# A change to a kernel

A Trainium2 kernel in raw Bass. Each change is traced through the code before it is run; then its result is given, and at the end why.

## The inputs

From the reference program:

~~~python
D_MODEL = 1024
BATCH = 1
SEQ = 256
DEPTH = 2
F32 = jnp.float32
DN_ALPHA = (2.0 * DEPTH) ** 0.25
DN_BETA = (8.0 * DEPTH) ** -0.25
LN_EPS = 1e-5
A_WIDTH = D_MODEL // 2
A_HEADS = 4
A_VDIM = A_WIDTH // A_HEADS
A_QKDIM = A_VDIM // 2
A_COLS = 3 * A_WIDTH
A_QBLOCK = 128
A_NORM_EPS = 1e-5
B_WIDTH = D_MODEL // 2
B_HEAD = 64
B_HEADS = B_WIDTH // B_HEAD
B_LORA_W = 64
B_LORA_A = 64
B_LORA_G = 128
B_COLS = 3 * B_WIDTH + B_LORA_W + B_LORA_A + B_LORA_G
B_SPLITS = (B_WIDTH, 2 * B_WIDTH, 3 * B_WIDTH, 3 * B_WIDTH + B_LORA_W, 3 * B_WIDTH + B_LORA_W + B_LORA_A)
B_LNX_EPS = 64e-5
C_DK = 128
C_DV = 128
C_KHEADS = D_MODEL // 128
C_VHEADS = 2 * C_KHEADS
C_QK_W = C_KHEADS * C_DK
C_V_W = C_VHEADS * C_DV
C_QKV_W = 2 * C_QK_W + C_V_W
C_COLS = C_QKV_W + C_V_W + 2 * C_VHEADS
C_SPLITS = (C_QKV_W, C_QKV_W + C_V_W, C_QKV_W + C_V_W + C_VHEADS)
C_CONV = 4
C_CHUNK = 64
C_NORM_EPS = 1e-6
N_EXPERTS = 64
TOP_K = 8
N_GROUPS = 8
TOPK_GROUPS = 4
ROUTE_SCALE = 2.5
~~~

The reference program's inputs, by name, type and shape:

~~~text
x: float32 [1, 256, 1024]
l0_w_in: float32 [1024, 3328]
l0_a_lambda: float32 [4, 64]
l0_a_norm_g: float32 [128]
l0_b_mix: float32 [1792]
l0_b_w0: float32 [512]
l0_b_w2: float32 [64, 512]
l0_b_a0: float32 [512]
l0_b_a2: float32 [64, 512]
l0_b_g2: float32 [128, 512]
l0_b_k_k: float32 [512]
l0_b_k_a: float32 [512]
l0_b_r_k: float32 [512]
l0_b_lnx_g: float32 [512]
l0_b_lnx_b: float32 [512]
l0_w_out: float32 [1024, 1024]
l0_ln1_g: float32 [1024]
l0_ln1_b: float32 [1024]
l0_router_w: float32 [1024, 64]
l0_router_b: float32 [64]
l0_exp_gate: float32 [64, 1024, 256]
l0_exp_up: float32 [64, 1024, 256]
l0_exp_down: float32 [64, 256, 1024]
l0_sh_gate: float32 [1024, 256]
l0_sh_up: float32 [1024, 256]
l0_sh_down: float32 [256, 1024]
l0_ln2_g: float32 [1024]
l0_ln2_b: float32 [1024]
l1_w_in: float32 [1024, 6176]
l1_conv_w: float32 [4, 4096]
l1_a_log: float32 [16]
l1_dt_bias: float32 [16]
l1_norm_g: float32 [128]
l1_w_out: float32 [2048, 1024]
l1_ln1_g: float32 [1024]
l1_ln1_b: float32 [1024]
l1_router_w: float32 [1024, 64]
l1_router_b: float32 [64]
l1_exp_gate: float32 [64, 1024, 256]
l1_exp_up: float32 [64, 1024, 256]
l1_exp_down: float32 [64, 256, 1024]
l1_sh_gate: float32 [1024, 256]
l1_sh_up: float32 [1024, 256]
l1_sh_down: float32 [256, 1024]
l1_ln2_g: float32 [1024]
l1_ln2_b: float32 [1024]
~~~

## The kernel

This version passes the check below. Parts that the changes do not touch are left out, as marked.

~~~python
# ... lines 1 to 5 stand in the diff
F32 = mybir.dt.float32
F32R = mybir.dt.float32r
I32 = mybir.dt.int32
ALU = mybir.AluOpType
ACT = mybir.ActivationFunctionType
AX = mybir.AxisListType.X
P = 128
SEQ, D = 256, 1024
TT = SEQ // P
KT = D // P
# ... lines 16 to 27 left out
RING = 4
WIDE = 4096
NARROW = 2048
CH = WIDE // KT
C_ID, C_STRICT, C_INCL, C_ONES, C_TRIU = 0, 128, 256, 384, 512
# ... lines 33 to 35 left out
C_SEG = C_HALF + P
C_LOW = C_SEG + P
C_IOTA = C_LOW + P
C_G8 = C_IOTA + SLOTS
# ... lines 40 to 46 stand in the diff
    f = np.arange(P)[None, :]
    same = (p // 64) == (f // 64)
    c = np.zeros((P, C_END), np.float32)
    c[:, C_ID:C_ID + P] = p == f
    c[:, C_STRICT:C_STRICT + P] = same & (p < f)
    c[:, C_INCL:C_INCL + P] = same & (p <= f)
    c[:, C_ONES:C_ONES + P] = 1.0
# ... lines 54 to 71 left out
class Sems(dict):
# ... lines 73 to 75 left out
    def __missing__(self, name):
        self[name] = self.ctx.enter_context(self.nc.semaphore(name))
        return self[name]
def spread(ap, axis, shape):
    return ap.unsqueeze(axis).broadcast_to(shape)
def build_program(nc, a, out, stages=("M0", "E0", "M1", "E1")):
    with ExitStack() as ctx:
# ... lines 83 to 91 stand in the diff
        lnb = sb("ln_bias", [P, D])
# ... lines 93 to 105 stand in the diff
        def cm(col, n=P):
            return cst[:, col:col + n]
        def area(at, *dims, base=arena):
            n = int(np.prod(dims))
            v = base[:, at:at + n]
            names = "abcd"[:len(dims)]
            if len(dims) == 1:
                return v
            return v.rearrange(f"p ({' '.join(names)}) -> p {' '.join(names)}", **dict(zip(names, dims)))
# ... lines 115 to 150 left out
        wide_at, narrow_at = {}, {}
        nw = nn = 0
        for st in stages:
# ... lines 154 to 162 left out
        ROOT = {name: n + 1 for n, name in enumerate(x for st in stages for x in roots.get(st, []) + ["ln_" + st])}
        def inv_root(act, t, name):
            act.wait_ge(S["square_ready"], ROOT[name])
            nc.scalar.activation(t, t, ACT.Ln).then_inc(S["root_ready"], 1)
            act.wait_ge(S["root_ready"], 2 * ROOT[name] - 1)
            nc.scalar.activation(t, t, ACT.Exp, scale=-0.5).then_inc(S["root_ready"], 1)
        def w_load(n):
# ... lines 170 to 175 stand in the diff
        raw = area(0, 14, SEQ + 1)
# ... lines 177 to 196 stand in the diff
        ncols = area(small + 418, 8)
        lam2 = area(small + 426, 2)
        lam = area(small + 428, 1)
        smax = area(small + 429, 2, 4)
        ssum = area(small + 437, 2, 4)
        arms = area(small + 445, 4)
        bonus = area(small + 449, TT, 8)
# ... lines 204 to 211 left out
        N = [area(1024 * i, 4, SEQ, base=nflat) for i in range(8)]
# ... lines 213 to 226 left out
        def wv(n, w):
            return wide[:, n % RING, 0:KT * w].rearrange("p (k c) -> p k c", k=KT)
        def unit0(h):
            return (h % 2) * 4 + h // 2
        def m0_loads(sp, wide_chunk):
            w_in = a["l0_w_in"].rearrange("(p k) c -> p k c", k=KT)
            n = wide_at["M0"]
            for c in range(7):
                wide_chunk(n + c, w_in[:, :, c * CH:min((c + 1) * CH, 3328)])
            w_out = a["l0_w_out"].rearrange("(p k) c -> p k c", k=KT)
            for c in range(2):
# ... lines 238 to 243 stand in the diff
                           ).then_inc(S["mixer_in"], 16)
            pool.dma_start(ang, a["l0_a_norm_g"].partition_broadcast(P)).then_inc(S["mixer_in"], 16)
            pool.dma_start(lora[0:64, :], a["l0_b_w2"]).then_inc(S["mixer_in"], 16)
            pool.dma_start(lora[64:128, :], a["l0_b_a2"]).then_inc(S["mixer_in"], 16)
# ... lines 248 to 253 stand in the diff
        def solve_pool(pool, s, AT):
            pool.wait_ge(S["AT_ready"], s + 1)
            for lv in range(LEVELS):
                for b in range(4):
# ... lines 258 to 261 left out
                    nc.gpsimd.tensor_tensor(QT_of(s)[:, 4 * b:4 * b + 4, :], AT[:, 4 * b:4 * b + 4, 0:P],
                                            spread(cm(C_LVL + lv * P), 1, [P, 4, P]), ALU.mult).then_inc(S["QT_ready"], 1)
# ... lines 264 to 303 left out
        def solve_dve(dve, v, s):
# ... lines 305 to 313 left out
            for lv in range(1, LEVELS):
                for b in range(4):
                    blk = slice(4 * b, 4 * b + 4)
                    if lv < LEVELS - 1:
                        dve.wait_ge(S["XQX_done"], 16 * s + 4 * (lv - 1) + b + 1)
                        dve.wait_ge(S["X_ready"], 20 * s + 4 * (lv - 1) + b + 1)
                        v.tensor_tensor(X[:, blk, :], X[:, blk, :], ps[:, 4 + 2 * (b % 2), :].rearrange("p (u c) -> p u c", u=4),
                                        ALU.subtract).then_inc(S["X_ready"], 1)
                    dve.wait_ge(S["XQXT_done"], 20 * s + 4 * (lv - 1) + b + 1)
                    dve.wait_ge(S["XT_ready"], 24 * s + 4 * (lv - 1) + b + 1)
                    v.tensor_tensor(XT[:, blk, :], XT[:, blk, :], ps[:, 5 + 2 * (b % 2), :].rearrange("p (u c) -> p u c", u=4),
                                    ALU.subtract).then_inc(S["XT_ready"], 1)
        def m0_pe(pe):
# ... lines 327 to 349 stand in the diff
                    for c in range(2):
                        r = slice(64 * c, 64 * c + 64)
                        bank, col = (4 + 2 * c + h // 2, (h % 2) * kw) if qb else (4 + c, h * kw)
                        last = mm(ps[:, bank, col:col + kw], qkT[r, h, qb * P:(qb + 1) * P], qkT[r, 4 + h, 0:kw],
# ... lines 354 to 374 left out
            pe.wait_ge(S["unit_out"], 6)
# ... lines 376 to 389 left out
            pe.wait_ge(S["mixer_in"], M0_IN)
# ... lines 391 to 487 left out
            for b in range(4):
                tt, half = divmod(b, 2)
# ... lines 490 to 493 left out
            for h in range(2):
                n = base + 7 + h
                pe.wait_ge(*w_load(n))
                for tt in range(TT):
                    for kt in range(KT):
                        last = mm(ps[:, 2 * tt + h, :], xT[:, kt, tt * P:(tt + 1) * P], wv(n, CH)[:, kt, :],
                                  start=(kt == 0), stop=(kt == KT - 1))
                last.then_inc(S["wide_used"], 1)
                if h == 0:
                    continue
        def m0_act(act):
# ... lines 505 to 512 stand in the diff
                elif u < 6:
                    nc.scalar.copy(vA[:, :, (u - 4) * 256:(u - 3) * 256], src).then_inc(S["unit_out"], 1)
                else:
                    nc.scalar.copy(raw[:, 2 * (u - 6):2 * (u - 6) + 2, 1:SEQ + 1], src).then_inc(S["unit_out"], 1)
            def softmax_exp(qb):
                act.wait_ge(S["shifted"], 2 - qb)
                kw = (qb + 1) * P
                A_(sc[:, :, :, 0:kw], sc[:, :, :, 0:kw], ACT.Exp).then_inc(S["probs_ready"], 1)
# ... lines 521 to 523 left out
            A_(lam2, lam2, ACT.Exp).then_inc(S["scalar_step"], 1)
# ... lines 525 to 535 left out
            A_(mixT[0:64, 12, :], mixT[0:64, 12, :], ACT.Tanh).then_inc(S["scalar_step"], 1)
            A_(mixT[:, 13, :], mixT[:, 13, :], ACT.Exp, scale=-1.0).then_inc(S["scalar_step"], 1)
            act.wait_ge(S["vector_step"], STEP["ncols_ready"])
            for r in range(2):
                act.wait_ge(S["lora_done"], r + 1)
                for t in range(4):
                    A_(N[2 * r][:, t, :], ps[:, 4 + 2 * r + t // 2, (t % 2) * SEQ:(t % 2 + 1) * SEQ], ACT.Exp,
                       bias=ncols[:, 4 * r + t:4 * r + t + 1], scale=-1.0).then_inc(S["decay_exp"], 1)
            act.wait_ge(S["tensor_step"], STEP["g_done"])
            nc.scalar.copy(g_tm, ps[:, 0:2, :]).then_inc(S["scalar_step"], 1)
            inv_root(act, N[7], "kk")
            act.wait_ge(S["vector_step"], STEP["cum_ready"])
            A_(N[0], N[0], ACT.Exp, scale=-EM).then_inc(S["decays"], 1)
            A_(N[5], N[1], ACT.Exp, scale=-EM).then_inc(S["decays"], 1)
            act.wait_ge(S["decays"], 2)
            A_(N[1], N[1], ACT.Exp, scale=EM).then_inc(S["decays"], 1)
            act.wait_ge(S["tensor_step"], STEP["bonus_done"])
            nc.scalar.copy(bonus, ps[:, 4, 0:16].rearrange("p (t h) -> p t h", t=TT)).then_inc(S["scalar_step"], 1)
            for q in range(4):
                act.wait_ge(S["factors_turned"], 2 * q + 1)
                nc.scalar.copy(tm4[:, q, 0, :], ps[:, 2 * q, :]).then_inc(S["tm_a"], 1)
            act.wait_ge(S["tensor_step"], STEP["bv_done"])
            nc.scalar.copy(BV, ps[:, 0:2, :]).then_inc(S["scalar_step"], 1)
            solve_act(act, 0)
            act.wait_ge(S["tensor_step"], STEP["xk_done"])
            nc.scalar.copy(XKT, ps[:, 2:4, :].rearrange("p a (t c) -> p a t c", t=4)).then_inc(S["scalar_step"], 1)
# ... lines 562 to 566 left out
        def m0_dve(dve, v, link):
            ts_, tt_, stt = v.tensor_scalar, v.tensor_tensor, v.scalar_tensor_tensor
            def bc(c0, n=4):
                return spread(cols[:, c0:c0 + n], 2, [P, n, SEQ])
            def mix_unit(u):
                i = 2 * (u - 6)
                dve.wait_ge(S["unit_out"], u + 1)
# ... lines 574 to 602 left out
            def softmax_b(qb):
# ... lines 604 to 612 left out
                tt_(attn[:, :, 0:kw], sc[:, 0, :, 0:kw], sc[:, 1, :, 0:kw], ALU.subtract).then_inc(S["attn_ready"], 1)
            def attnT_out(qb):
                dve.wait_ge(S["attn_turned"], 2 - qb)
                if qb:
                    v.tensor_copy(attnT, ps[:, 6:8, :].rearrange("p b (h k c) -> p (b h) k c", h=2, k=2)).then_inc(S["attnT_ready"], 1)
# ... lines 618 to 681 left out
            tt_(N[6], N[6], bc(30), ALU.mult).then_inc(S["vector_step"], 1)
# ... lines 683 to 690 left out
            tt_(gammaT, N[4], N[1], ALU.mult).then_inc(S["vector_step"], 1)
            for q in range(4):
                dve.wait_ge(S["factors_turned"], 2 * q + 2)
                dve.wait_ge(S["tm_a"], q + 1)
                v.tensor_copy(tm4[:, q, 1, :], ps[:, 2 * q + 1, :]).then_inc(S["tm_ready"], 2)
# ... lines 696 to 739 left out
            ts_(gvar, gvar, 1.0 / 64, 64e-5, ALU.mult, ALU.add).then_inc(S["square_ready"], 1)
# ... lines 741 to 749 left out
            tt_(y_tok[:, :, 512:1024], Y2, g_tm, ALU.mult).then_inc(S["rwkv_out"], 1)
# ... lines 751 to 754 left out
            dve.wait_ge(S["wide_used"], RING + wide_at["M0"] + 9)
        M1_UNITS, VH, KH = 24, 16, 8
        qkF = area(0, 16, SEQ)
        yT16 = area(0, 16, SEQ)
        k_tm = area(4096, TT, KH, P)
# ... lines 760 to 763 left out
        craw = area(16384, 2, 2, SEQ + 4)
# ... lines 765 to 768 left out
        w_ba = area(0, KT, 32, base=lngf)
        ong = area(256, P, base=lngf)
        alog = area(384, VH, base=lngf)
        dtb = area(400, VH, base=lngf)
        beta = area(416, TT, VH, base=lngf)
        xa = area(448, TT, VH, base=lngf)
        ab = area(480, TT, VH, base=lngf)
        gg = area(512, TT, VH, base=lngf)
        gcs = area(544, TT, VH, base=lngf)
        eg = area(576, TT, VH, base=lngf)
        kd = area(608, TT, VH, base=lngf)
        bg = area(640, TT, VH, base=lngf)
        glb = area(672, 4, VH, base=lngf)
        wflat = wide[:, :, :].rearrange("p a b -> p (a b)")
        X1, XT1, T11, QT1, AT1, vb, kbg, Ed = (area(2048 * i, VH, P, base=wflat) for i in range(8))
# ... lines 784 to 789 stand in the diff
            w_in = a["l1_w_in"].rearrange("(p k) c -> p k c", k=KT)
            n = wide_at["M1"]
            for c in range(12):
                wide_chunk(n + c, w_in[:, :, c * CH:(c + 1) * CH])
            w_out = a["l1_w_out"].rearrange("(p k) c -> p k c", k=16)
            sp.wait_ge(S["uw_out"], 4)
            for c in range(4):
# ... lines 797 to 802 stand in the diff
            pool.dma_start(ccols, a["l1_conv_cols"].rearrange("p (t j) -> p t j", j=4)).then_inc(S["mixer_in"], 16)
            pool.dma_start(ong, a["l1_norm_g"].partition_broadcast(P)).then_inc(S["mixer_in"], 16)
# ... lines 805 to 812 stand in the diff
                for b in range(4):
                    TTg(Dr[:, 4 * b:4 * b + 4, :], spread(cm(C_SEG), 1, [P, 4, P]),
                        spread(gg[:, r, 4 * b:4 * b + 4], 2, [P, 4, P]), ALU.mult).then_inc(S["seg_ready"], 1)
                kk = spread(k_tm[:, r], 2, [P, KH, 2, P])
                pool.wait_ge(S["k_tm_ready"], 4)
                TTg(kbg.rearrange("p (h r) c -> p h r c", r=2), kk,
# ... lines 819 to 821 left out
                TTg(kdec.rearrange("p (h r) c -> p h r c", r=2), kk,
                    spread(kd[:, r, :].rearrange("p (h r) -> p h r", r=2), 3, [P, KH, 2, P]), ALU.mult).then_inc(S["kdec_ready"], 1)
                solve_pool(pool, SOLVE1 + r, AT1)
            pool.wait_ge(S["gdn_out"], 2)
        def m1_pe(pe):
# ... lines 827 to 859 stand in the diff
                        for hf in range(2):
                            for o in range(2):
                                c = 2 * tt + hf
                                last = mm(ps[64 * o:64 * o + 64, 7, (4 + c) * VH:(5 + c) * VH],
                                          cst[:, C_HALF + 64 * hf:C_HALF + 64 * hf + 64], gg[:, tt, :], start=True, stop=True)
# ... lines 865 to 874 left out
                if 10 <= u < 14:
                    b = u - 10
                    pe.wait_ge(S["sq_ready"], b + 1)
                    if b:
                        pe.wait_ge(S["square_ready"], ROOT[f"qk{b - 1}"])
# ... lines 880 to 886 stand in the diff
                    pe.wait_ge(S["qk_normed"], 3 + b)
                    if b:
                        pe.wait_ge(S["k_tm_ready"], 2)
                    for tt in range(TT):
                        for t in range(4):
                            last = tr(ps[:, 6 + tt, t * P:(t + 1) * P], qkF[:, 8 + 4 * b + t, tt * P:(tt + 1) * P], ident)
                        last.then_inc(S["k_turned"], 1)
            for r in range(2):
                tok = slice(r * P, (r + 1) * P)
                for b in range(4):
                    pe.wait_ge(S["seg_ready"], 4 * r + b + 1)
                    if r == 0:
                        pe.wait_ge(S["unit_out"], U0 + M1_UNITS)
# ... lines 900 to 903 left out
                if r == 0:
                    pe.wait_ge(S["k_tm_ready"], 4)
# ... lines 906 to 973 left out
            for j in range(4):
                n = base + 12 + j
                pe.wait_ge(*w_load(n))
                w4 = wide[:, n % RING, :].rearrange("p (k c) -> p k c", k=4)
                for tt in range(TT):
                    for h in range(2):
                        for k in range(4):
                            last = mm(ps[:, 2 * tt + h, :], yT16[:, 4 * j + k, tt * P:(tt + 1) * P], w4[:, k, h * 512:(h + 1) * 512],
                                      start=(j == 0 and k == 0), stop=(j == 3 and k == 3))
# ... lines 983 to 996 stand in the diff
                A_(dst, cacc[:, u % 2], ACT.Silu).then_inc(S["conv_act"], 1)
            def v_unit(u):
                act.wait_ge(S["v_turned"], u - 7)
# ... lines 1000 to 1013 stand in the diff
                    A_(z_tm[:, :, 2 * (u - 16):2 * (u - 16) + 2, :], ps[:, u % 4, :].rearrange("p (a b c) -> p a b c", a=TT, b=2),
                       ACT.Silu).then_inc(S["unit_out"], 1)
                if 1 <= u <= 16:
# ... lines 1017 to 1031 stand in the diff
                    A_(Ed[:, 4 * b:4 * b + 4, :], ps[:, b, :].rearrange("p (u c) -> p u c", u=4), ACT.Exp).then_inc(S["seg_exp"], 1)
                for b in range(4):
                    act.wait_ge(S["at_turned"], 4 * r + b + 1)
                    if r:
                        act.wait_ge(S["av_done"], 8)
                    nc.scalar.copy(aT_[:, 4 * b:4 * b + 4, :], ps[:, 4 + b, :].rearrange("p (u c) -> p u c", u=4)).then_inc(S["aT_out"], 1)
                solve_act(act, SOLVE1 + r)
                act.wait_ge(S["w1_done"], 4 * r + 4)
                nc.scalar.copy(wT, ps[:, 4:8, :].rearrange("p b (u c) -> p (b u) c", u=4)).then_inc(S["uw_out"], 1)
                inv_root(act, o_ms[:, r, :], f"gdn{r}")
            for i in (0, 2, 4, 6):
                tt, q = divmod(i, 4)
                act.wait_ge(S["outs_turned"], B4 + i + 1)
                nc.scalar.copy(yT16[:, 4 * q:4 * q + 4, tt * P:(tt + 1) * P], ps[:, i, :].rearrange("p (k t) -> p k t", k=4)
# ... lines 1046 to 1065 stand in the diff
                    dve.wait_ge(S["conv_act"], u - 1)
                elif u >= 10:
                    dve.wait_ge(S["v_turned"], u - 9)
                for j in range(4):
                    for t in range(2):
                        w = ccols[:, 2 * u + t, j:j + 1]
                        src = craw[:, u % 2, t, j:j + SEQ]
                        dst = cacc[:, u % 2, t, :]
                        if j == 0:
                            last = ts_(dst, src, w, None, ALU.mult)
                        else:
                            last = stt(out=dst, in0=src, scalar=w, in1=dst, op0=ALU.mult, op1=ALU.add)
# ... lines 1078 to 1109 stand in the diff
                    v.tensor_copy(k_tm[:, tt, 4 * b:4 * b + 4, :], ps[:, 6 + tt, :].rearrange("p (t c) -> p t c", t=4)
                                  ).then_inc(S["k_tm_ready"], 1)
            dve.wait_ge(S["qk_normed"], 4)
            dve.wait_ge(S["v_turned"], 8)
            dve.wait_ge(S["unit_out"], U0 + M1_UNITS)
            v.memset(St, 0.0).then_inc(S["state_ready"], 1)
# ... lines 1116 to 1123 stand in the diff
                    dve.wait_ge(S["seg_exp"], 4 * r + b + 1)
                    link(tt_(Ed[:, blk, :], Ed[:, blk, :], spread(cm(C_LOW), 1, [P, 4, P]), ALU.mult))
                dve.wait_ge(S["kkqk_done"], 2 * r + 2)
                for b in range(4):
                    blk = slice(4 * b, 4 * b + 4)
# ... lines 1129 to 1132 left out
                    tt_(A1[:, blk, :], A1[:, blk, :], spread(beta[:, r, blk], 2, [P, 4, P]), ALU.mult).then_inc(S["A_ready"], 1)
# ... lines 1134 to 1140 left out
                tt_(vb, v_tm[:, r], spread(beta[:, r, :], 2, [P, VH, P]), ALU.mult).then_inc(S["vb_ready"], 1)
# ... lines 1142 to 1147 left out
                for hf in range(2):
# ... lines 1149 to 1152 left out
                    for b in range(4):
                        blk = slice(4 * b, 4 * b + 4)
                        dve.wait_ge(S["wS_done"], 4 * c + b + 1)
                        tt_(vnew[rows, blk, :], u_[rows, blk, :], bank(b), ALU.subtract).then_inc(S["vnew_ready"], 1)
# ... lines 1157 to 1174 left out
                ts_(o_ms[:, r, :], o_ms[:, r, :], 1.0 / P, 1e-6, ALU.mult, ALU.add).then_inc(S["square_ready"], 1)
# ... lines 1176 to 1178 left out
                tt_(o, o, spread(o_ms[:, r, :], 2, [P, VH, P]), ALU.mult).then_inc(S["gdn_out"], 1)
# ... lines 1180 to 1184 left out
            dve.wait_ge(S["wide_used"], RING + wide_at["M1"] + 16)
# ... lines 1186 to 1192 left out
        def _(sp):
            sp.dma_start(x_tok[:, :, :], a["x"][0].rearrange("(t p) d -> p t d", p=P)).then_inc(S["x_in"], 16)
            sp.dma_start(cst[:, :], a["constants"]).then_inc(S["const_in"], 16)
            def wide_chunk(n, src):
                sp.wait_ge(S["wide_used"], n + 1)
                nk, w = src.shape[1:]
                dst = wide[:, n % RING, 0:nk * w].rearrange("p (k c) -> p k c", k=nk)
                for k0, k1 in ((0, nk // 4), (nk // 4, nk // 2), (nk // 2, nk)):
                    sp.dma_start(dst[:, k0:k1, :], src[:, k0:k1, :]).then_inc(w_load(n)[0], 16)
# ... lines 1202 to 1275 left out
        def _(pe):
            mm = nc.tensor.matmul
            def turn_x(i):
# ... lines 1279 to 1283 left out
                for b in range(4):
                    tt, half = divmod(b, 2)
                    for k in range(4):
                        kt = 4 * half + k
# ... lines 1288 to 1299 left out
            def expert_loop(o, iters, base, wide0, narrow0, k):
                q = S
                with pe.Fori(0, iters) as it:
                    pe.wait_ge(q[o + "onehot_ready"], it + (base + k + 1))
                    gather(o)
                    for p in range(2):
                        for e in range(2):
                            n = wide0 + 2 * p + e
                            pe.wait_ge(q[f"{o}wide_loaded{n % RING}"], it * 48 + 48 * (n // RING + 1))
                        for kt in range(KT):
                            if p == 0 and kt % 2 == 0:
                                pe.wait_ge(q[o + ("gathered_lo" if kt < 4 else "gathered_hi")], it * 2 + (2 * base + kt % 4 // 2 + 1))
                            for e in range(2):
                                last = mm(ps[64 * e:64 * e + 64, 4 + p, :], hTe[:, p, kt, 64 * e:64 * e + 64],
                                          gu_view((wide0 + 2 * p + e) % RING, kt), start=(kt == 0), stop=(kt == KT - 1))
                                if kt == KT - 1:
                                    last.then_inc(q[o + ("wide_used" if e == 0 else "gate_up_done")], 1)
                                if (p, kt, e) == (1, 0, 0):
                                    last.then_inc(q[o + "wide_used"], 1)
# ... lines 1319 to 1325 left out
                    for p in range(2):
                        def turn_pair(p):
                            pe.wait_ge(q[o + "act_ready"], it * 2 + (2 * base + p + 1))
                            for j in range(2):
                                t = nc.tensor.transpose(ps[:, 4 + p, j * P:(1 + j) * P], act_tok[:, p, j::2], ident)
                                if (p, j) == (0, 0):
                                    t.then_inc(q[o + "wide_used"], 1)
# ... lines 1333 to 1336 left out
                        for e in range(2):
                            n = narrow0 + 2 * p + e
                            pe.wait_ge(q[f"{o}narrow_loaded{n % RING}"], it * 16 + 16 * (n // RING + 1))
# ... lines 1340 to 1363 left out
            pe.sem_inc(S["wide_used"], RING)
            pe.sem_inc(S["narrow_used"], RING)
            for i, st in enumerate(stages):
                turn_x(i)
                pe.wait_ge(S["xT_ready"], 4 * (i + 1))
# ... lines 1369 to 1379 left out
                pe.wait_ge(*w_load(n))
# ... lines 1381 to 1391 left out
                mm(ps[:, 5, 2 * NE:3 * NE], cm(C_ONES), sel[:, 1, :], start=False, stop=True).then_inc(S["ranks_done"], 1)
                pe.wait_ge(S["shared_act"], k + 1)
                pe.wait_ge(*n_load(m))
                for tt in range(TT):
                    for h in range(2):
                        for j in range(2):
# ... lines 1398 to 1400 left out
                            if (tt, h, j) == (1, 1, 0):
                                last.then_inc(S["wide_used"], 1)
# ... lines 1403 to 1407 left out
                with pe.If(many > SLOTS):
                    o = "over_"
                    pe.sem_inc(S[o + "wide_used"], RING)
                    pe.sem_inc(S[o + "narrow_used"], RING)
                    expert_loop(o, O_ITERS, 0, 0, 0, 0)
# ... lines 1413 to 1418 stand in the diff
                    nc.scalar.copy(xT[:, 4 * half:4 * half + 4, tt * P:(tt + 1) * P],
                                   ps[:, 4 + b, :].rearrange("p (k t) -> p k t", k=4)).then_inc(S["xT_ready"], 1)
            def expert_loop(o, iters, base):
                with act.Fori(0, iters) as it:
                    for b in range(2):
                        act.wait_ge(S[o + "gathered"], it * 4 + (4 * base + b + 1))
                        nc.scalar.copy(hTe[:, :, 2 * b:2 * b + 2, :].rearrange("p q k s -> p k q s"),
# ... lines 1426 to 1453 left out
        def _(dve):
            v = nc.vector
            order = [0]
            def link(ins):
                order[0] += 1
# ... lines 1459 to 1464 stand in the diff
                    v.tensor_copy(xT[:, 4 * half:4 * half + 4, tt * P:(tt + 1) * P],
                                  ps[:, 4 + b, :].rearrange("p (k t) -> p k t", k=4)).then_inc(S["xT_ready"], 1)
            def layer_norm(i):
                for tt in range(TT):
# ... lines 1469 to 1477 left out
                v.tensor_scalar(rstd[:, :], mv[:, :, 1], LN_EPS, None, ALU.add).then_inc(S["square_ready"], 1)
                dve.wait_ge(S["root_ready"], 2 * ROOT["ln_" + stages[i]])
# ... lines 1480 to 1495 left out
            def expert_loop(o, iters, base, col0, k):
                one_hots(o, col0)
                gated(o, col0, base + k + 1)
                with dve.Fori(0, iters) as it:
# ... lines 1500 to 1518 left out
                    def y_out(p, h):
                        dve.wait_ge(S[o + "y_lo"], it * 4 + (4 * base + 2 * p + h + 1))
                        v.tensor_tensor(y_parts[:, p, 1, h * 512:(h + 1) * 512], ps[:, 6 + h, :],
                                        y_parts[:, p, 0, h * 512:(h + 1) * 512].bitcast(F32), ALU.subtract).then_inc(S[o + "y_hi"], 1)
# ... lines 1523 to 1617 left out
~~~

## The check

Each version is built for the chip and then run in the instruction-level simulator with its race detector on. The run must end, and the outputs must be finite and agree with the reference within bounds. A version can fail by a data race, a semaphore race, a deadlock, NaN or inf, wrong values, a read of memory that it has not written, or a refusal by the build. The simulator fills memory that was never written with NaN and refuses most reads of bytes that still belong to an earlier tile.

## Change 1, to the kernel above

~~~diff
--- before.py
+++ after.py
@@ -1,5 +1,5 @@
 import math
-from contextlib import ExitStack
+from contextlib import ExitStack, contextmanager
 import numpy as np
 import concourse.bass as bass
 from concourse import mybir
@@ -40,7 +40,9 @@
 C_HEAD = C_G8 + NG * NG
 C_END = C_HEAD + 32
 SLOPES = [2.0 ** (-8.0 * (i + 1) / 4) for i in range(4)]
-MIX_ARENA = 20000
+MIX_ARENA = 20016
+XL1_AT = 14336
+XL0_AT, XL0B_AT = 7184, 18448
 N_M = {"M0": 9, "M1": 16}
 def constants():
     p = np.arange(P)[:, None]
@@ -83,9 +85,22 @@
         S = Sems(nc, ctx)
         def sb(name, shape, dt=F32):
             return ctx.enter_context(nc.sbuf_tensor(name, shape, dt))
+        under = []
+        @contextmanager
+        def aliases():
+            with ExitStack() as stack:
+                under.append(stack)
+                yield
+                under.pop()
+        def rounded(name, *dims, dt=F32R):
+            return under[-1].enter_context(nc.sbuf_tensor(name, [P, *dims], dt))
         wide = sb("wide_ring", [P, RING, WIDE])
+        with aliases():
+            w_parts = rounded("w_parts", 2, 2, KT, 256)
         narrow = sb("narrow_ring", [P, RING, NARROW])
         x_tok = sb("x_tok", [P, TT, D])
+        with aliases():
+            xT_hi = rounded("xT_high", KT, SEQ)
         xT = sb("xT", [P, KT, SEQ])
         cst = sb("constants_sb", [P, C_END])
         lng = sb("ln_gain", [P, D])
@@ -93,13 +108,19 @@
         stats = sb("ln_stats", [P, TT, 2, 6])
         mv = sb("ln_mean_var", [P, TT, 2])
         rstd = sb("ln_rstd", [P, TT])
-        with ExitStack() as under:
-            def rounded(name, *dims):
-                return under.enter_context(nc.sbuf_tensor(name, [P, *dims], F32R))
+        with aliases():
             h_parts = rounded("h_parts", TT, 2, KT, P)
             oh = rounded("one_hots", TT, EPI, SLOTS)
             ohT = rounded("one_hots_turned", 2, SEQ)
             y_parts = rounded("y_parts", 2, 2, D)
+        with aliases():
+            rounded("below_xT_low_1", XL1_AT, dt=F32)
+            xT_lo1 = rounded("xT_low_1", KT, SEQ)
+        with aliases():
+            rounded("below_xT_low_0a", XL0_AT, dt=F32)
+            xT_lo0a = rounded("xT_low_0a", KT // 2, SEQ)
+            rounded("below_xT_low_0b", XL0B_AT - XL0_AT - KT // 2 * SEQ, dt=F32)
+            xT_lo0b = rounded("xT_low_0b", KT // 2, SEQ)
         arena = sb("arena", [P, MIX_ARENA])
         ps = ctx.enter_context(nc.psum_tensor("ps", [P, 8, 512], F32))
         ident = cst[:, C_ID:C_ID + P]
@@ -170,6 +191,51 @@
             return S[f"wide_loaded{n % RING}"], 48 * (n // RING + 1)
         def n_load(n):
             return S[f"narrow_loaded{n % RING}"], 16 * (n // RING + 1)
+        mixers = [st for st in stages if st[0] == "M"]
+        W0 = {st: 13 * mixers.index(st) for st in mixers}
+        X0 = {st: 4 * mixers.index(st) for st in mixers}
+        UNITS = {"M0": 13, "M1": 24}
+        def x_low(st, kt):
+            if st == "M1":
+                return xT_lo1[:, kt]
+            return (xT_lo0a if kt < 4 else xT_lo0b)[:, kt % 4]
+        def x_low4(st, half):
+            if st == "M1":
+                return xT_lo1[:, 4 * half:4 * half + 4]
+            return (xT_lo0b if half else xT_lo0a)[:, :]
+        def unit_weights(st, u):
+            n = wide_at[st] + u // 2
+            w = 256 if (st, u) == ("M0", 12) else CH
+            return n, wide[:, n % RING, 0:KT * w].rearrange("p (k c) -> p k c", k=KT)[:, :, (u % 2) * 256:(u % 2) * 256 + 256]
+        def split_high(act, st, u):
+            n, w = unit_weights(st, u)
+            act.wait_ge(*w_load(n))
+            if u >= 2:
+                act.wait_ge(S["unit_done"], W0[st] + u - 1)
+            nc.scalar.copy(w_parts[:, u % 2, 0], w).then_inc(S["w_high"], 1)
+        def split_low(eng, ns, st, u):
+            n, w = unit_weights(st, u)
+            eng.wait_ge(S["w_high"], W0[st] + u + 1)
+            ns.tensor_tensor(w_parts[:, u % 2, 1], w, w_parts[:, u % 2, 0].bitcast(F32), ALU.subtract).then_inc(S[f"w_low{u % 2}"], 1)
+        def project(pe, st, u, token_major):
+            pe.wait_ge(S["w_high"], W0[st] + u + 1)
+            if u >= 4:
+                pe.wait_ge(S["unit_out"], W0[st] + u - 3)
+            wp = w_parts[:, u % 2]
+            for half in range(2):
+                tok = slice(half * P, (half + 1) * P)
+                for n in range(3 * KT):
+                    kt, part = (n // 2, n % 2) if n < 2 * KT else (n - 2 * KT, 0)
+                    wt = wp[:, 0 if n < 2 * KT else 1, kt]
+                    xt = x_low(st, kt) if part else xT_hi[:, kt]
+                    if (half, n) == (0, 2 * KT):
+                        before = (W0[st] + 1 - u % 2) // 2
+                        pe.wait_ge(S[f"w_low{u % 2}"], before + u // 2 + 1)
+                    lhsT, rhs = (xt[:, tok], wt) if token_major else (wt[:, tok], xt)
+                    last = nc.tensor.matmul(ps[:, u % 4, half * 256:(half + 1) * 256], lhsT, rhs, start=(n == 0), stop=(n == 3 * KT - 1))
+                    if (half, n) == (0, 2 * KT) and (u % 2 or u == UNITS[st] - 1):
+                        last.then_inc(S["wide_used"], 1)
+            last.then_inc(S["unit_done"], 1)
         def gu_view(slot, kt):
             return wide[:, slot, :].rearrange("p (g k f) -> p k g f", g=2, k=KT)[:, kt, :, :]
         M0_UNITS = 13
@@ -177,20 +243,20 @@
         mixT = area(3600, 14, SEQ)
         at_ = area(0, 16, 2 * P)
         bt_ = area(4096, 16, 2 * P)
-        KR = area(8192, 4, 2, SEQ)
-        betaT = area(10240, 4, SEQ)
-        gammaT = area(11264, 4, SEQ)
-        tm4 = area(12288, 4, TT, 512)
+        KR = area(8208, 4, 2, SEQ)
+        betaT = area(10256, 4, SEQ)
+        gammaT = area(11280, 4, SEQ)
+        tm4 = area(12304, 4, TT, 512)
         beta_tm, gamma_tm, V_tm, kappa_tm = (tm4[:, i] for i in range(4))
-        y_tok = area(16384, TT, D)
-        g_tm = area(18432, TT, 512)
-        qkT = area(8192, 8, SEQ)
-        vA = area(10240, TT, 512)
-        alibi = area(11264, 4, SEQ)
-        sc = area(12288, 2, 4, SEQ)
-        attn = area(14336, 4, SEQ)
-        attnT = area(15360, 4, 2, P)
-        small = 19456
+        y_tok = area(16400, TT, D)
+        g_tm = area(18448, TT, 512)
+        qkT = area(8208, 8, SEQ)
+        vA = area(10256, TT, 512)
+        alibi = area(11280, 4, SEQ)
+        sc = area(12304, 2, 4, SEQ)
+        attn = area(14352, 4, SEQ)
+        attnT = area(15376, 4, 2, P)
+        small = 19472
         cols = area(small, 34)
         al = area(small + 34, 4, 64)
         ang = area(small + 290, P)
@@ -238,6 +304,7 @@
                 wide_chunk(n + 7 + c, w_out[:, :, c * CH:(c + 1) * CH])
             sp.wait_ge(S["rwkv_out"], 1)
         def m0_params(pool):
+            split_low(pool, nc.gpsimd, "M0", 0)
             pool.dma_start(cols, a["l0_b_cols"]).then_inc(S["mixer_in"], 16)
             pool.dma_start(alibi, a["alibi"].rearrange("p (h k) -> p h k", h=4)).then_inc(S["mixer_in"], 16)
             pool.dma_start(al, a["l0_a_lambda"].rearrange("a b -> (a b)").partition_broadcast(P).rearrange("p (a b) -> p a b", a=4)
@@ -248,6 +315,8 @@
             pool.dma_start(g2_sb, a["l0_b_g2"]).then_inc(S["mixer_in"], 16)
             pool.dma_start(lnxg, a["l0_b_lnx_g"].partition_broadcast(P)).then_inc(S["mixer_in"], 16)
             pool.dma_start(lnxb, a["l0_b_lnx_b"].partition_broadcast(P)).then_inc(S["mixer_in"], 16)
+            for u in range(1, M0_UNITS):
+                split_low(pool, nc.gpsimd, "M0", u)
             solve_pool(pool, 0, at_)
             pool.wait_ge(S["rwkv_out"], 1)
         M0_IN = 16 * 9
@@ -327,23 +396,7 @@
             mm = nc.tensor.matmul
             base = wide_at["M0"]
             def unit(u):
-                n = base + u // 2
-                w = CH if n < base + 6 else 256
-                if u % 2 == 0:
-                    pe.wait_ge(*w_load(n))
-                if u >= 4:
-                    pe.wait_ge(S["unit_out"], u - 3)
-                wc = wv(n, w)
-                off = (u % 2) * 256
-                for half in range(2):
-                    for kt in range(KT):
-                        if u in (4, 5):
-                            last = mm(ps[:, u % 4, half * 256:(half + 1) * 256], xT[:, kt, half * P:(half + 1) * P],
-                                      wc[:, kt, off:off + 256], start=(kt == 0), stop=(kt == KT - 1))
-                        else:
-                            last = mm(ps[:, u % 4, half * 256:(half + 1) * 256], wc[:, kt, off + half * P:off + (half + 1) * P],
-                                      xT[:, kt, :], start=(kt == 0), stop=(kt == KT - 1))
-                last.then_inc(S["unit_done"], 1)
+                project(pe, "M0", u, u in (4, 5))
             def scores(qb):
                 kw = (qb + 1) * P
                 for h in range(4):
@@ -505,8 +558,8 @@
             A_ = nc.scalar.activation
             def unit_out(u):
                 act.wait_ge(S["unit_done"], u + 1)
-                if u % 2 or u == M0_UNITS - 1:
-                    act.sem_inc(S["wide_used"], 1)
+                if u + 2 < M0_UNITS:
+                    split_high(act, "M0", u + 2)
                 src = ps[:, u % 4, :].rearrange("p (t c) -> p t c", t=2)
                 if u < 4:
                     nc.scalar.mul(qkT[:, 2 * u:2 * u + 2, :], src, 0.125 if u < 2 else 1.0).then_inc(S["unit_out"], 1)
@@ -784,6 +837,12 @@
         Dr, A1, at1 = X1, XT1, T11
         u_, wT, kdec, vnew = (area(2048 * i, VH, P, base=nflat) for i in range(4))
         M1_IN = 16 * 5
+        xF = area(6144, KT, SEQ)
+        def squares(b):
+            return area(4096 + 1024 * (b % 2), 4, SEQ)
+        def norms(b):
+            return area(11264 + 2048 * (b % 2), 4, SEQ)
+        GSTEP = {name: n + 1 for n, name in enumerate(("craw_zero", "gates_ready", "kd_ready", "vnew_zero"))}
         had = 1 if "M0" in stages else 0
         U0, P0, B3, B4 = 13 * had, M0_IN * had, 3 * had, 4 * had
         def m1_loads(sp, wide_chunk):
@@ -797,6 +856,8 @@
                 wide_chunk(n + 12 + c, w_out[:, 4 * c:4 * c + 4, :])
             sp.wait_ge(S["gdn_out"], 2)
         def m1_params(pool):
+            split_low(pool, nc.gpsimd, "M1", 0)
+            split_low(pool, nc.gpsimd, "M1", 1)
             if len(stages) > 1 and stages[0] != "M1":
                 pool.wait_ge(S["ln_done"], stages.index("M1"))
             pool.dma_start(w_ba, a["l1_w_in"].rearrange("(p k) c -> p k c", k=KT)[:, :, 6144:6176]).then_inc(S["mixer_in"], 16)
@@ -805,8 +866,13 @@
             pool.dma_start(alog, a["l1_a_log"].partition_broadcast(P)).then_inc(S["mixer_in"], 16)
             pool.dma_start(dtb, a["l1_dt_bias"].partition_broadcast(P)).then_inc(S["mixer_in"], 16)
             TTg = nc.gpsimd.tensor_tensor
+            split_low(pool, nc.gpsimd, "M1", 2)
+            pool.wait_ge(S["xT_ready"], 4 * (stages.index("M1") + 1))
+            TTg(xF, xT_hi[:, :, :].bitcast(F32), xT_lo1[:, :, :].bitcast(F32), ALU.add).then_inc(S["x_high"], 1)
+            for u in range(4, M1_UNITS, 2):
+                split_low(pool, nc.gpsimd, "M1", u)
             for r in range(2):
-                pool.wait_ge(S["gates_ready"], 1)
+                pool.wait_ge(S["gdn_step"], GSTEP["gates_ready"])
                 pool.wait_ge(S["unit_out"], U0 + M1_UNITS)
                 if r:
                     pool.wait_ge(S["uw_out"], 2)
@@ -827,33 +893,18 @@
             mm = nc.tensor.matmul
             tr = nc.tensor.transpose
             base = wide_at["M1"]
-            pe.wait_ge(S["mixer_in"], P0 + M1_IN)
-            for tt in range(TT):
-                for kt in range(KT):
-                    last = mm(ps[:, 5, tt * 32:(tt + 1) * 32], xT[:, kt, tt * P:(tt + 1) * P], w_ba[:, kt, :],
-                              start=(kt == 0), stop=(kt == KT - 1))
-            last.then_inc(S["ba_done"], 1)
-            def unit(u):
-                n = base + u // 2
-                if u % 2 == 0:
-                    pe.wait_ge(*w_load(n))
-                if u >= 4:
-                    pe.wait_ge(S["unit_out"], U0 + u - 3)
-                wc = wv(n, CH)
-                off = (u % 2) * 256
-                for half in range(2):
-                    for kt in range(KT):
-                        if u >= 16:
-                            last = mm(ps[:, u % 4, half * 256:(half + 1) * 256], xT[:, kt, half * P:(half + 1) * P],
-                                      wc[:, kt, off:off + 256], start=(kt == 0), stop=(kt == KT - 1))
-                        else:
-                            last = mm(ps[:, u % 4, half * 256:(half + 1) * 256], wc[:, kt, off + half * P:off + (half + 1) * P],
-                                      xT[:, kt, :], start=(kt == 0), stop=(kt == KT - 1))
-                last.then_inc(S["unit_done"], 1)
             for u in range(M1_UNITS):
-                unit(u)
-                if u == 1:
-                    pe.wait_ge(S["gates_ready"], 1)
+                project(pe, "M1", u, u >= 16)
+                if u == 3:
+                    pe.wait_ge(S["mixer_in"], P0 + M1_IN)
+                    pe.wait_ge(S["x_high"], X0["M1"] + 5)
+                    for tt in range(TT):
+                        for kt in range(KT):
+                            last = mm(ps[:, 5, tt * 32:(tt + 1) * 32], xF[:, kt, tt * P:(tt + 1) * P], w_ba[:, kt, :],
+                                      start=(kt == 0), stop=(kt == KT - 1))
+                    last.then_inc(S["ba_done"], 1)
+                if u == 5:
+                    pe.wait_ge(S["gdn_step"], GSTEP["gates_ready"])
                     for tt in range(TT):
                         mm(ps[:, 7, tt * VH:(tt + 1) * VH], cm(C_INCL), gg[:, tt, :], start=True, stop=True)
                         mm(ps[:, 7, (2 + tt) * VH:(3 + tt) * VH], cm(C_HALF), gg[:, tt, :], start=True, stop=True)
@@ -880,7 +931,7 @@
                     else:
                         pe.wait_ge(S["gsums_out"], 3)
                     for t in range(4):
-                        last = mm(ps[:, 6 + t // 2, (t % 2) * SEQ:(t % 2 + 1) * SEQ], cm(C_ONES), N[b][:, t, :], start=True, stop=True)
+                        last = mm(ps[:, 6 + t // 2, (t % 2) * SEQ:(t % 2 + 1) * SEQ], cm(C_ONES), squares(b)[:, t, :], start=True, stop=True)
                     last.then_inc(S["ss_done"], 1)
                 if u in (18, 20):
                     b = (u - 18) // 2
@@ -983,14 +1034,15 @@
                 last.then_inc(S["wide_used"], 1)
         def m1_act(act):
             A_ = nc.scalar.activation
-            act.wait_ge(S["ba_done"], 1)
-            ba = ps[:, 5, 0:64].rearrange("p (t c) -> p t c", t=TT)
-            A_(beta, ba[:, :, 0:VH], ACT.Exp, scale=-1.0).then_inc(S["beta_exp"], 1)
-            A_(alog, alog, ACT.Exp).then_inc(S["beta_exp"], 1)
-            act.wait_ge(S["abs_ready"], 1)
-            A_(ab, ab, ACT.Exp, scale=-1.0).then_inc(S["abs_exp"], 1)
-            act.wait_ge(S["abs_ready"], 2)
-            A_(ab, ab, ACT.Ln).then_inc(S["abs_exp"], 1)
+            def gates():
+                act.wait_ge(S["ba_done"], 1)
+                ba = ps[:, 5, 0:64].rearrange("p (t c) -> p t c", t=TT)
+                A_(beta, ba[:, :, 0:VH], ACT.Exp, scale=-1.0).then_inc(S["beta_exp"], 1)
+                A_(alog, alog, ACT.Exp).then_inc(S["beta_exp"], 1)
+                act.wait_ge(S["abs_ready"], 1)
+                A_(ab, ab, ACT.Exp, scale=-1.0).then_inc(S["abs_exp"], 1)
+                act.wait_ge(S["abs_ready"], 2)
+                A_(ab, ab, ACT.Ln).then_inc(S["abs_exp"], 1)
             def silu_unit(u):
                 act.wait_ge(S["conv_done"], u + 1)
                 dst = qkF[:, 2 * u:2 * u + 2, :] if u < 8 else cacc[:, u % 2]
@@ -1000,14 +1052,18 @@
                 nc.scalar.copy(v_tm[:, :, 2 * (u - 8):2 * (u - 8) + 2, :],
                                ps[:, 4 + u % 2, :].rearrange("p (a b c) -> p a b c", a=TT, b=2)).then_inc(S["v_out"], 1)
             for u in range(M1_UNITS):
+                if u == 4:
+                    gates()
                 act.wait_ge(S["unit_done"], U0 + u + 1)
-                if u % 2:
-                    act.sem_inc(S["wide_used"], 1)
+                if u + 2 < M1_UNITS:
+                    split_high(act, "M1", u + 2)
+                if u == 20:
+                    act.wait_ge(S["qk_normed"], 4)
                 if u < 16:
                     if u >= 2:
                         act.wait_ge(S["conv_done"], u - 1)
                     else:
-                        act.wait_ge(S["craw_zero"], 1)
+                        act.wait_ge(S["gdn_step"], GSTEP["craw_zero"])
                     nc.scalar.copy(craw[:, u % 2, :, 3:SEQ + 3], ps[:, u % 4, :].rearrange("p (t c) -> p t c", t=2)
                                    ).then_inc(S["unit_out"], 1)
                 else:
@@ -1017,15 +1073,15 @@
                     silu_unit(u - 1)
                 if 10 <= u <= 17:
                     v_unit(u - 2)
-                if u == 2:
+                if u == 6:
                     act.wait_ge(S["gsums_done"], 1)
                     A_(eg, ps[:, 7, 0:2 * VH].rearrange("p (t h) -> p t h", t=TT), ACT.Exp).then_inc(S["gsums_out"], 1)
                     A_(glb, ps[:, 7, 4 * VH:8 * VH].rearrange("p (t h) -> p t h", t=4), ACT.Exp).then_inc(S["gsums_out"], 1)
-                    act.wait_ge(S["kd_ready"], 1)
+                    act.wait_ge(S["gdn_step"], GSTEP["kd_ready"])
                     A_(kd, kd, ACT.Exp).then_inc(S["kd_exp"], 1)
                 if 12 <= u < 16:
                     b = u - 12
-                    inv_root(act, N[4 + b], f"qk{b}")
+                    inv_root(act, norms(b), f"qk{b}")
             for r in range(2):
                 for b in range(4):
                     act.wait_ge(S["dsum_done"], 4 * r + b + 1)
@@ -1046,20 +1102,20 @@
                                ).then_inc(S["outsT_ready"], 1)
         def m1_dve(dve, v, link):
             ts_, tt_, stt = v.tensor_scalar, v.tensor_tensor, v.scalar_tensor_tensor
-            v.memset(craw[:, :, :, 0:3], 0.0).then_inc(S["craw_zero"], 1)
-            dve.wait_ge(S["mixer_in"], P0 + M1_IN)
-            dve.wait_ge(S["ba_done"], 1)
-            dve.wait_ge(S["beta_exp"], 2)
-            link(tt_(xa, ps[:, 5, 0:64].rearrange("p (t c) -> p t c", t=TT)[:, :, VH:2 * VH], spread(dtb, 1, [P, TT, VH]), ALU.add))
-            link(ts_(ab, xa, -1.0, None, ALU.mult))
-            tt_(ab, ab, xa, ALU.max).then_inc(S["abs_ready"], 1)
-            dve.wait_ge(S["abs_exp"], 1)
-            ts_(ab, ab, 1.0, None, ALU.add).then_inc(S["abs_ready"], 1)
-            link(ts_(beta, beta, 1.0, None, ALU.add))
-            link(v.reciprocal(beta, beta))
-            dve.wait_ge(S["abs_exp"], 2)
-            link(stt(out=gg, in0=xa, scalar=0.0, in1=ab, op0=ALU.max, op1=ALU.add))
-            stt(out=gg, in0=gg, scalar=-1.0, in1=spread(alog, 1, [P, TT, VH]), op0=ALU.mult, op1=ALU.mult).then_inc(S["gates_ready"], 1)
+            v.memset(craw[:, :, :, 0:3], 0.0).then_inc(S["gdn_step"], 1)
+            def gates():
+                dve.wait_ge(S["ba_done"], 1)
+                dve.wait_ge(S["beta_exp"], 2)
+                link(tt_(xa, ps[:, 5, 0:64].rearrange("p (t c) -> p t c", t=TT)[:, :, VH:2 * VH], spread(dtb, 1, [P, TT, VH]), ALU.add))
+                link(ts_(ab, xa, -1.0, None, ALU.mult))
+                tt_(ab, ab, xa, ALU.max).then_inc(S["abs_ready"], 1)
+                dve.wait_ge(S["abs_exp"], 1)
+                ts_(ab, ab, 1.0, None, ALU.add).then_inc(S["abs_ready"], 1)
+                link(ts_(beta, beta, 1.0, None, ALU.add))
+                link(v.reciprocal(beta, beta))
+                dve.wait_ge(S["abs_exp"], 2)
+                link(stt(out=gg, in0=xa, scalar=0.0, in1=ab, op0=ALU.max, op1=ALU.add))
+                stt(out=gg, in0=gg, scalar=-1.0, in1=spread(alog, 1, [P, TT, VH]), op0=ALU.mult, op1=ALU.mult).then_inc(S["gdn_step"], 1)
             def conv(u):
                 dve.wait_ge(S["unit_out"], U0 + u + 1)
                 if 2 <= u < 10:
@@ -1078,32 +1134,42 @@
                         if (j, t) != (3, 1):
                             link(last)
                 last.then_inc(S["conv_done"], 1)
-            for u in range(17):
+            for u in range(22):
+                if u % 2:
+                    split_low(dve, v, "M1", u + 2)
+                if u == 0:
+                    dve.wait_ge(S["mixer_in"], P0 + M1_IN)
+                if u == 4:
+                    gates()
                 if u < 16:
                     conv(u)
-                if u == 2:
+                if u == 6:
                     dve.wait_ge(S["gsums_done"], 1)
                     dve.wait_ge(S["gsums_out"], 2)
                     link(v.tensor_copy(gcs, ps[:, 7, 0:2 * VH].rearrange("p (t h) -> p t h", t=TT)))
-                    tt_(kd, ps[:, 7, 2 * VH:4 * VH].rearrange("p (t h) -> p t h", t=TT), gcs, ALU.subtract).then_inc(S["kd_ready"], 1)
+                    tt_(kd, ps[:, 7, 2 * VH:4 * VH].rearrange("p (t h) -> p t h", t=TT), gcs, ALU.subtract).then_inc(S["gdn_step"], 1)
                     link(tt_(bg, beta, eg, ALU.mult))
-                    dve.wait_ge(S["kd_ready"], 1)
+                    dve.wait_ge(S["gdn_step"], GSTEP["kd_ready"])
                     v.engine_nop().then_inc(S["gsums_out"], 1)
                 if 9 <= u < 13:
                     b = u - 9
                     dve.wait_ge(S["conv_act"], 2 * b + 2)
+                    if b >= 2:
+                        dve.wait_ge(S["ss_done"], b - 1)
                     q4 = qkF[:, 4 * b:4 * b + 4, :]
-                    tt_(N[b], q4, q4, ALU.mult).then_inc(S["sq_ready"], 1)
-                if 11 <= u < 15:
-                    b = u - 11
-                    dve.wait_ge(S["ss_done"], b + 1)
-                    ts_(N[4 + b], ps[:, 6:8, :].rearrange("p b (t c) -> p (b t) c", t=2), 1e-6, float(P) if b < 2 else 1.0,
-                        ALU.add, ALU.mult).then_inc(S["square_ready"], 1)
+                    tt_(squares(b), q4, q4, ALU.mult).then_inc(S["sq_ready"], 1)
                 if 12 < u < 17:
                     b = u - 13
                     dve.wait_ge(S["root_ready"], 2 * ROOT[f"qk{b}"])
                     q4 = qkF[:, 4 * b:4 * b + 4, :]
-                    tt_(q4, q4, N[4 + b], ALU.mult).then_inc(S["qk_normed"], 1)
+                    tt_(q4, q4, norms(b), ALU.mult).then_inc(S["qk_normed"], 1)
+                if 11 <= u < 15:
+                    b = u - 11
+                    dve.wait_ge(S["ss_done"], b + 1)
+                    if b >= 2:
+                        dve.wait_ge(S["qk_normed"], b - 1)
+                    ts_(norms(b), ps[:, 6:8, :].rearrange("p b (t c) -> p (b t) c", t=2), 1e-6, float(P) if b < 2 else 1.0,
+                        ALU.add, ALU.mult).then_inc(S["square_ready"], 1)
             for b in range(2):
                 for tt in range(TT):
                     dve.wait_ge(S["k_turned"], 2 * b + tt + 1)
@@ -1116,8 +1182,8 @@
             for _ in range(3):
                 dve.wait_ge(S["state_ready"], B4 + 1)
                 v.engine_nop().then_inc(S["state_ready"], 1)
-            v.memset(vnew, 0.0).then_inc(S["vnew_zero"], 1)
-            dve.wait_ge(S["vnew_zero"], 1)
+            v.memset(vnew, 0.0).then_inc(S["gdn_step"], 1)
+            dve.wait_ge(S["gdn_step"], GSTEP["vnew_zero"])
             for r in range(2):
                 for b in range(4):
                     blk = slice(4 * b, 4 * b + 4)
@@ -1413,6 +1479,16 @@
         @block.scalar
         def _(act):
             def turn_x(i):
+                st = stages[i]
+                if st[0] == "M":
+                    split_high(act, st, 0)
+                    split_high(act, st, 1)
+                    for b in range(4):
+                        act.wait_ge(S["x_turned"], 4 * i + b + 1)
+                        tt, half = divmod(b, 2)
+                        nc.scalar.copy(xT_hi[:, 4 * half:4 * half + 4, tt * P:(tt + 1) * P],
+                                       ps[:, 4 + b, :].rearrange("p (k t) -> p k t", k=4)).then_inc(S["x_high"], 1)
+                    return
                 for b in (0, 2):
                     act.wait_ge(S["x_turned"], 4 * i + b + 1)
                     tt, half = divmod(b, 2)
@@ -1459,6 +1535,15 @@
                 ins.then_inc(S["dve_order"], 1)
                 dve.wait_ge(S["dve_order"], order[0])
             def turn_x(i):
+                st = stages[i]
+                if st[0] == "M":
+                    for b in range(4):
+                        dve.wait_ge(S["x_high"], X0[st] + b + 1)
+                        tt, half = divmod(b, 2)
+                        tok = slice(tt * P, (tt + 1) * P)
+                        v.tensor_tensor(x_low4(st, half)[:, :, tok], ps[:, 4 + b, :].rearrange("p (k t) -> p k t", k=4),
+                                        xT_hi[:, 4 * half:4 * half + 4, tok].bitcast(F32), ALU.subtract).then_inc(S["xT_ready"], 1)
+                    return
                 for b in (1, 3):
                     dve.wait_ge(S["x_turned"], 4 * i + b + 1)
                     tt, half = divmod(b, 2)
~~~

### Trace

1. The hunks, in order.
   - Import of `contextmanager`; constants `MIX_ARENA = 20016`, `XL1_AT`, `XL0_AT`, `XL0B_AT`.
   - `aliases()` places `w_parts` under `narrow`, `xT_hi` under `xT`, and `xT_lo1`, `xT_lo0a`, `xT_lo0b` under `arena`.
   - New helpers `x_low`, `unit_weights`, `split_high`, `split_low`, `project`, on semaphores `w_high`, `w_low0`, `w_low1`, `wide_used`, `unit_done`.
   - M0 arena offsets from 8192 up move by 16.
   - M0 Pool gets 13 `split_low` calls; M0 PE uses `project`; M0 ACT calls `split_high(u + 2)`.
   - M1 gains `xF`, `squares`, `norms`, `GSTEP`.
   - M1 Pool does low splits 0, 1, 2, then even units, and adds `xF`.
   - M1 PE moves the ba matmuls after unit 3 and the gate sums after unit 5.
   - M1 ACT moves gates to u == 4, sums to u == 6, and adds a wait at u == 20.
   - M1 DVE loops over 22 trips with odd low splits; squares, norms and `qk_normed` are rearranged.
   - `turn_x` on ACT and DVE writes `xT_hi` and the low part.

2. Space and offsets. `w_parts` is 2·2·8·256 = 8192 words, exactly `RING * NARROW`. `xT_hi` equals `xT` in size. `mixT` ends at 3600 + 3584 = 7184, where `xT_lo0a` starts; it ends at 8208, where `qkT` starts. `xT_lo0b` covers 18448 to 19472, the bytes of `g_tm`; `small` starts at 19472. The arena grows by 64 bytes; `C_END` cannot be formed from the printed lines. `g_tm` is written from PSUM only after `g_done`, after the lora work on unit outputs, so it follows the projections.

3. Do all low splits exist? M0 Pool does 0 and 1..12. M1 Pool does 0, 1, 2, 4, 6, ..., 22. M1 DVE does u + 2 for u = 1, 3, ..., 21, which is 3, 5, ..., 23. All 24 are present. `before` for M1, with W0 = 13: even 14 // 2 = 7, matching M0 units 0..12 even; odd 13 // 2 = 6. `w_low1` has two incrementers in M1, Pool for unit 1 and DVE for unit 3. DVE's increment needs `w_high` for 3, hence unit 1 done, hence Pool's increment seen. That closes.

4. Is a half of `w_parts` overwritten early? `split_high` for u >= 2 waits `unit_done` at W0 + u − 1, so unit u − 2 has finished, and that unit waited for its low split. For `wide_used`, the matmul at (0, 16) of an odd unit carries the increment after `w_low` has been met, so both reads of the chunk are over. M0 gives 7 with unit 12, M1 gives 12. That matches the final waits 9 and 16 once the output chunks are added.

5. `x_high`: M1 has X0 = 4; four ACT copies reach 8, Pool reaches 9, and PE waits X0 + 5 = 9. Pool first waits `xT_ready` at its full count, which follows all four copies. PE holds `xT_ready` before the stage. Closed.

6. Operand legality: the Trainium skill's PSUM page bars GpSimd from PSUM. Pool's new operands `w`, `w_parts`, `xT_hi`, `xT_lo1`, `xF` are all in SBUF. A matmul output half is 256 fp32 columns, inside one bank.

7. M1 scratch. `squares(0)` and `squares(1)` are 4096..6144, the bytes of `k_tm`. For b = 2 DVE waits `ss_done` 1, for b = 3 it waits 2, and k_tm is written after `ss_done` 4. `norms(2)` reuses the slot of `norms(0)` at trip 13, after `qk_normed` 1 in the same trip, because the two blocks are swapped. The base of `z_tm` is left out; the wait `qk_normed` 4 at u == 20 is ACT's guard there.

8. Trips 9 to 16, for a cycle. PE after unit 10 waits `sq_ready` 1, from DVE trip 9. DVE trip 9 starts with `split_low` 11, needing `w_high` of unit 11, from ACT trip 9, needing unit 9 done. It is done. PE after unit 13 waits `square_ready` for qk2, from DVE trip 13, which needs `split_high(15)` from ACT trip 13 and unit 13 done. That is done before the PE wait. No cycle here.

9. Trips 17 to 21. Can DVE's longer loop hold back what PE needs? The loop was `range(17)` and is now `range(22)`, with `if u % 2: split_low(dve, v, "M1", u + 2)`. The `k_tm` copies stand after the loop, at its indentation: `for b in range(2): for tt in range(TT): dve.wait_ge(S["k_turned"], 2 * b + tt + 1)`, then `.then_inc(S["k_tm_ready"], 1)`.
   PE at u == 18 (b = 0) waits `qk_normed` 3, turns k and goes on. PE at u == 20, after `project(20)`, has b = 1 and runs `pe.wait_ge(S["k_tm_ready"], 2)` before `project(21)`.
   DVE trip 17 needs `w_high` of unit 19, with unit 17 done: met. Trip 19 needs unit 21's high split, from ACT trip 19 with unit 19 done: met. Trip 21 runs `split_low` for unit 23 and waits `w_high` at 13 + 23 + 1 = 37.

10. Who brings `w_high` to 37? Only `split_high(act, "M1", 23)`, called in ACT trip u = 21 after `act.wait_ge(S["unit_done"], U0 + 22)`. That count is PE's unit 21. PE stands before unit 21, waiting for `k_tm_ready` 2. DVE, which alone prints an increment of `k_tm_ready`, stands in trip 21. ACT waits for PE, DVE for ACT, PE for DVE. Could another increment fill `k_tm_ready`? The four copies make the 4 that Pool and PE later wait for, so the count leaves none over.

11. Could timing avoid it? `k_tm_ready` stays 0 until trip 21 passes, and trip 21 cannot pass before PE gets beyond its wait. Each engine takes these waits in program order, so every schedule meets the cycle in M1. M0 has no such loop, since Pool does all its low splits and PE waits for nothing behind them.

12. Forecast: races in the new aliases close on the printed lines, but the three-engine cycle at PE u == 20, ACT u == 21 and DVE u == 21 is certain. The run should stop in the M1 stage with a deadlock.

Verdict before the run: it deadlocks (chance of passing: 3 in 100).

### Result

The version deadlocked.

~~~text
DeadlockException: Deadlock detected!
simulate(): machine quiescent with 36 timeline(s) still parked — deadlock:
  core 0 I-355: parked on SemWait { wait: SyncWait { sync_type: semaphore, id: 142, ant_name: Some("uw_out"), wait_mode: sem_ge_imm, wait_value: Some(4), wait_reg: None }, receive_overhead_ns: 0 }
  core 0 I-3880: parked on SemWait { wait: SyncWait { sync_type: semaphore, id: 160, ant_name: Some("k_tm_ready"), wait_mode: sem_ge_imm, wait_value: Some(2), wait_reg: None }, receive_overhead_ns: 29 }
  core 0 I-6204: parked on SemWait { wait: SyncWait { sync_type: semaphore, id: 165, ant_name: Some("unit_done"), wait_mode: sem_ge_imm, wait_value: Some(35), wait_reg: None }, receive_overhead_ns: 4 }
  core 0 I-725: parked on SemWait { wait: SyncWait { sync_type: semaphore, id: 158, ant_name: Some("unit_out"), wait_mode: sem_ge_imm, wait_value: Some(37), wait_reg: None }, receive_overhead_ns: 35 }
[cut]
~~~

## Trying a fix

Steps 9 and 10 found it: I-3880 waits for `k_tm_ready` 2, I-6204 for `unit_done` 35, which is 13 + 22; DVE's `w_high` 37 falls in the cut part. The repair puts unit 23's low split after the first two `k_tm` copies.

~~~diff
--- before.py
+++ after.py
@@ -1135,5 +1135,5 @@
                             link(last)
                 last.then_inc(S["conv_done"], 1)
-            for u in range(22):
+            for u in range(21):
                 if u % 2:
                     split_low(dve, v, "M1", u + 2)
@@ -1172,4 +1172,6 @@
                         ALU.add, ALU.mult).then_inc(S["square_ready"], 1)
             for b in range(2):
+                if b:
+                    split_low(dve, v, "M1", M1_UNITS - 1)
                 for tt in range(TT):
                     dve.wait_ge(S["k_turned"], 2 * b + tt + 1)
~~~

The first two copies need only `k_turned` 2, from PE at u == 18. They release PE through unit 21, then ACT's split 23, then DVE's low split. Trip 21 did nothing else, so `w_low1` still reaches 6 + 12. The remaining copies precede the `unit_out` wait and the `vnew` memset as before. The main risk is a race or wrong value in the unreached M1 tail, or numbers out of bounds. Chance of passing: 83 in 100.

The patched version passed the check.

The run confirms that the patched version ends and agrees with the reference; it was not run on a chip. The patch cures the fault. It adds no order beyond what the kernel already has, since `split_high` of unit 23 already follows unit 21, which PE holds behind `k_tm_ready` 2. It gives up only the uniform loop: one odd split now stands outside it. The two hunks were tested together.

## Why change 1 failed

The deciding rule is in the code: a wait must not need, directly or through the waits of other engines, an increment that stands behind that same wait in its own engine's program.

In the kernel before the change the `k_tm` copies also followed the loop, but it was `range(17)` and held no low split. A chip would hang too: no schedule meets these waits, and the Trainium skill's page "Debugging Trainium Hangs" lists an unsatisfiable set of waits as a cause.

The trace in hindsight. The forecast was right. Steps 9 and 10 decided it, by placing the `k_tm` copies after the 22-trip loop and asking who brings `w_high` to 37. The result confirms two of the three sides, those of PE and ACT; the vector side is in no printed entry and comes from the code. Step 2 on `g_tm` following the lora work and step 7 on `z_tm` rest partly on left-out lines. The deadlock does not settle those; the patched version keeps the same layouts and passed the check. Step 11 is right that M0 has no such loop, since the printed waits place the stop in M1, but its reason is false: PE waits for `mixer_in` at `M0_IN`, and Pool issues those loads behind the low split of unit 0. That split needs only `w_high` 1, which ACT raises without waiting for a unit. Step 12 goes too far in saying that the races in the new aliases close on the printed lines: the loads into `narrow`, whose bytes `w_parts` shares, are left out.

To carry over. When a change adds waits to an engine's program, in longer loops or elsewhere, check each increment that stands behind them: whether another engine needs it before it can produce what the new waits need.
